# A change to a kernel

A Trainium2 kernel in raw Bass. Each change is traced through the code before it is run; then its result is given, and at the end why.

## The inputs

From the reference program:

~~~python
D_MODEL = 1024
BATCH = 1
SEQ = 256
DEPTH = 2
DEC_BATCH = 1
DEC_SEQ = 512
PAST_LEN = 128
N_MIXERS = 2
N_A_LAYERS = (DEPTH + 1) // 2
N_B_LAYERS = DEPTH // 2
HA = 16
Q_LORA = 384
KV_LORA = 256
DN = 64
DR = 32
DV = 64
ROPE_THETA_A = 10000.0
HB = 16
KVB = 8
HD = 128
ROPE_THETA_B = 10000.0
GRID_W = 64
N_EXPERTS = 16
EXPERT_FF = 1024
EC_CAPACITY_FACTOR = 2
Q_BLOCK = 128
RMS_EPS = 1e-6
kernel_name = "hybrid_mla_axialgqa_ec_moe_encoder"
_drawn_inputs = setup_inputs
def setup_inputs(seed: int = 0) -> dict:
    key = jax.random.key(seed)
    ks = jax.random.split(key, 24)
    def nrm(k, shape, scale):
        return jax.random.normal(k, shape, dtype=jnp.float32) * scale
    def gain(k, shape):
        return 1.0 + 0.01 * jax.random.normal(k, shape, dtype=jnp.float32)
    D = D_MODEL
    return {
        "x_prompt": nrm(ks[0], (BATCH, SEQ, D), 1.0),
        "x_sample": nrm(ks[1], (DEC_BATCH, DEC_SEQ, D), 1.0),
        "g_attn_a": gain(ks[2], (N_A_LAYERS, D)),
        "w_in_a": nrm(ks[3], (N_A_LAYERS, D, Q_LORA + KV_LORA + DR), D ** -0.5),
        "g_q_a": gain(ks[4], (N_A_LAYERS, Q_LORA)),
        "w_uq_a": nrm(ks[5], (N_A_LAYERS, Q_LORA, HA * (DN + DR)), Q_LORA ** -0.5),
        "g_kv_a": gain(ks[6], (N_A_LAYERS, KV_LORA)),
        "w_ukv_a": nrm(ks[7], (N_A_LAYERS, KV_LORA, HA * (DN + DV)), KV_LORA ** -0.5),
        "w_o_a": nrm(ks[8], (N_A_LAYERS, HA * DV, D), (HA * DV) ** -0.5),
        "g_attn_b": gain(ks[9], (N_B_LAYERS, D)),
        "w_qkv_b": nrm(ks[10], (N_B_LAYERS, D, (HB + 2 * KVB) * HD), D ** -0.5),
        "g_qn_b": gain(ks[11], (N_B_LAYERS, HD)),
        "g_kn_b": gain(ks[12], (N_B_LAYERS, HD)),
        "w_o_b": nrm(ks[13], (N_B_LAYERS, HB * HD, D), (HB * HD) ** -0.5),
        "g_ffn": gain(ks[14], (DEPTH, D)),
        "w_router": nrm(ks[15], (DEPTH, D, N_EXPERTS), D ** -0.5),
        "w_gate": nrm(ks[16], (DEPTH, N_EXPERTS, D, EXPERT_FF), D ** -0.5),
        "w_up": nrm(ks[17], (DEPTH, N_EXPERTS, D, EXPERT_FF), D ** -0.5),
        "w_down": nrm(ks[18], (DEPTH, N_EXPERTS, EXPERT_FF, D), EXPERT_FF ** -0.5),
        "g_final": gain(ks[19], (D,)),
    }
def setup_inputs(seed=0):
    import zlib
    import numpy as np
    out = dict(_drawn_inputs(seed))
    spreads = {}
    factors = {'g_attn_a': 7.171,
     'g_q_a': 8.0,
     'g_kv_a': 8.0,
     'g_attn_b': 8.0,
     'g_qn_b': 8.0,
     'g_kn_b': 8.0,
     'g_ffn': 3.274,
     'g_final': 5.678}
    for name, (base, spread) in spreads.items():
        noise = np.random.default_rng([zlib.crc32(name.encode()), seed]).standard_normal(out[name].shape)
        drawn = base * np.exp(spread * noise) if base else spread * noise
        out[name] = jnp.asarray(drawn.astype(out[name].dtype))
    for name, factor in factors.items():
        out[name] = (out[name] * factor).astype(out[name].dtype)
    return out
~~~

## The kernel

This version passes the check below. Parts that the changes do not touch are left out, as marked.

~~~python
from contextlib import ExitStack
import numpy as np
import concourse.bass as bass
from concourse import mybir
F32 = mybir.dt.float32
F32R = mybir.dt.float32r
U32 = mybir.dt.uint32
ALU = mybir.AluOpType
ACT = mybir.ActivationFunctionType
AX = mybir.AxisListType
P = 128
D = 1024
KD = D // P
PROMPT, SAMPLE = 256, 512
N = PROMPT + SAMPLE
TILES = N // P
PROMPT_TILES = PROMPT // P
EPS = 1e-6
HEADS = 16
GROUPS = HEADS // 2
Q_LORA, KV_LORA, DN, DR, DV = 384, 256, 64, 32, 64
KQ, KKV = Q_LORA // P, KV_LORA // P
W_IN = Q_LORA + KV_LORA + DR
ARENA_FREE_A = KD * W_IN + KQ * HEADS * (DN + DR) + KKV * HEADS * (DN + DV)
HD = 128
# ... lines 26 to 33 left out
UNITS = [(0, 0), (0, 1), (2, 0), (4, 0), (2, 1), (4, 1)]
NU = len(UNITS)
SLOTS = 12
SLOT = 2 * D
SPLITS = 4
def keys_of(unit):
    return (0, PROMPT_TILES) if UNITS[unit][0] < PROMPT_TILES else (PROMPT_TILES, TILES - PROMPT_TILES)
def wait(engine, semaphore, count):
    if isinstance(count, int) and count <= 0:
        return
    engine.wait_ge(semaphore, count)
class Space:
    def __init__(self, nc, stack, prefix):
        self.nc, self.stack, self.prefix, self.sems = nc, stack, prefix, []
    def sb(self, name, shape, dtype=F32):
        return self.stack.enter_context(self.nc.sbuf_tensor(self.prefix + name, shape, dtype))
    def psum(self, name, shape, dtype=F32):
        return self.stack.enter_context(self.nc.psum_tensor(self.prefix + "ps_" + name, shape, dtype))
    def sem(self, name):
        self.sems.append(self.nc.alloc_semaphore(self.prefix + name))
        return self.sems[-1]
# ... lines 55 to 57 left out
def token_rows(x_prompt, x_sample, t):
    if t < PROMPT_TILES:
        return x_prompt[0, t * P:(t + 1) * P, :]
    return x_sample[0, (t - PROMPT_TILES) * P:(t - PROMPT_TILES + 1) * P, :]
def row_broadcast(vector):
    return vector.partition_broadcast(P)
class InputNorm:
    def __init__(self, s, x_tile_of, gain_row, xnT, psum, x, xn, junk, gain, xnT_lo=None):
        self.x_tile_of, self.gain_row, self.xnT, self.ps = x_tile_of, gain_row, xnT, psum
        self.xnT_lo = xnT_lo
        self.x, self.xn, self.junk, self.gain = x, xn, junk, gain
        self.ssq = s.sb("norm_ssq", [P, TILES])
        self.mean = s.sb("norm_mean", [P, TILES])
        self.rstd = s.sb("norm_rstd", [P, TILES])
        self.x_landed = [s.sem("norm_x_landed0"), s.sem("norm_x_landed1")]
        self.gain_landed = s.sem("norm_gain_landed")
        self.ssq_ready = s.sem("norm_ssq_ready")
        self.mean_ready = s.sem("norm_mean_ready")
        self.rstd_ready = s.sem("norm_rstd_ready")
        self.xn_ready = s.sem("norm_xn_ready")
        self.turned = s.sem("norm_turned")
        self.copied_act = s.sem("norm_copied_act")
        self.copied_dve = s.sem("norm_copied_dve")
    def act_tile(self, act, t):
        act.wait_ge(self.x_landed[t % 2], 16 * (t // 2 + 1))
        wait(act, self.ssq_ready, t)
        act.activation(self.junk, self.x[:, t % 2, :], ACT.Square,
                       accum_out=self.ssq[:, t:t + 1]).then_inc(self.ssq_ready, 1)
    def act_copy(self, act, t):
        act.wait_ge(self.turned, t + 1)
        if self.xnT_lo is None:
            act.activation(self.xnT[:, 0:KD // 2, t * P:(t + 1) * P], self.ps[:, 0, :, :],
                           ACT.Copy).then_inc(self.copied_act, 1)
        else:
            act.activation(self.xnT[:, :, t * P:(t + 1) * P], self.ps[:, :, :, :].rearrange("p b k n -> p (b k) n"),
                           ACT.Copy).then_inc(self.copied_act, 1)
# ... lines 94 to 100 left out
    def dve_tile(self, dve, t):
# ... lines 102 to 105 left out
        wait(dve, self.turned, t - 1)
        dve.scalar_tensor_tensor(out=self.xn[:, t % 2, :], in0=self.x[:, t % 2, :],
                                 scalar=self.rstd[:, t:t + 1], in1=self.gain,
                                 op0=ALU.mult, op1=ALU.mult).then_inc(self.xn_ready, 1)
    def dve_copy(self, dve, t):
        if self.xnT_lo is None:
            dve.wait_ge(self.turned, t + 1)
            dve.tensor_copy(self.xnT[:, KD // 2:KD, t * P:(t + 1) * P],
                            self.ps[:, 1, :, :]).then_inc(self.copied_dve, 1)
        else:
            dve.wait_ge(self.copied_act, t + 1)
            at = slice(t * P, (t + 1) * P)
            dve.tensor_tensor(self.xnT_lo[:, :, at], self.ps[:, :, :, :].rearrange("p b k n -> p (b k) n"),
                              self.xnT[:, :, at], ALU.subtract).then_inc(self.copied_dve, 1)
    def pe_tile(self, pe, t, ident):
        pe.wait_ge(self.xn_ready, t + 1)
        wait(pe, self.copied_act, t)
        wait(pe, self.copied_dve, t)
        for k in range(KD):
# ... lines 125 to 138 stand in the diff
        self.rinv = s.sb("rinv", [P, 2, 2])
        self.scores_done = s.sem("scores_done")
        self.rowmax_done = s.sem("rowmax_done")
        self.negmax_done = s.sem("negmax_done")
        self.exp_done = s.sem("exp_done")
        self.turned = s.sem("probs_turned")
        self.copied_act = s.sem("probs_copied_act")
        self.copied_dve = s.sem("probs_copied_dve")
        self.rinv_done = s.sem("rinv_done")
        self.pv_done = s.sem("pv_done")
        self.out_done = s.sem("out_done")
        self.stored = [s.sem("stored0"), s.sem("stored1")]
    def pe_scores(self, pe, n, unit, qT, kT, q_index, k_index):
        wait(pe, self.exp_done, 2 * n - 2)
        key, nk = keys_of(unit)
        tile, _ = UNITS[unit]
        for j in range(2):
# ... lines 156 to 161 stand in the diff
        for j in range(2):
            pe.wait_ge(self.exp_done, 2 * n + j + 1)
            wait(pe, self.out_done, 2 * n - 1 + j)
            for k in range(nk):
                last = pe.transpose(self.T[:, j, k, :], self.probs[:, unit % 2, j, k * P:(k + 1) * P], ident)
            last.then_inc(self.turned, 1)
    def pe_pv(self, pe, n, unit, v_of):
        key, nk = keys_of(unit)
        for j in range(2):
            pe.wait_ge(self.copied_act if j == 0 else self.copied_dve, n + 1)
            for k in range(nk):
                last = pe.matmul(self.T[:, j, 0, 0:self.dv], self.probsT[:, j, k, :], v_of(key + k),
                                 start=(k == 0), stop=(k == nk - 1))
            last.then_inc(self.pv_done, 1)
    def act_exp(self, act, n, unit):
        _, nk = keys_of(unit)
        act.wait_ge(self.negmax_done, n + 1)
        wait(act, self.turned, 2 * n - 2)
        wait(act, self.rinv_done, n - 1)
        for j in range(2):
            act.activation(self.probs[:, unit % 2, j, 0:nk * P], self.S[:, unit % 2, j, 0:nk * P], ACT.Exp,
                           bias=self.negmax[:, unit % 2, j:j + 1], scale=self.scale,
                           accum_out=self.rowsum[:, unit % 2, j:j + 1]).then_inc(self.exp_done, 1)
    def act_copy(self, act, n, unit):
        _, nk = keys_of(unit)
        act.wait_ge(self.turned, 2 * n + 1)
        wait(act, self.pv_done, 2 * n - 1)
        act.activation(self.probsT[:, 0, 0:nk, :], self.T[:, 0, 0:nk, :], ACT.Copy).then_inc(self.copied_act, 1)
    def dve_max(self, dve, n, unit):
        _, nk = keys_of(unit)
        dve.wait_ge(self.scores_done, n + 1)
# ... lines 193 to 196 left out
        wait(dve, self.exp_done, 2 * n - 2)
        dve.tensor_scalar(self.negmax[:, unit % 2, :], self.rowmax[:, unit % 2, :], -self.scale, None,
                          ALU.mult).then_inc(self.negmax_done, 1)
    def dve_copy(self, dve, n, unit):
        _, nk = keys_of(unit)
        dve.wait_ge(self.turned, 2 * n + 2)
        wait(dve, self.pv_done, 2 * n)
        dve.tensor_copy(self.probsT[:, 1, 0:nk, :], self.T[:, 1, 0:nk, :]).then_inc(self.copied_dve, 1)
    def dve_rinv(self, dve, n, unit):
        dve.wait_ge(self.exp_done, 2 * n + 2)
        wait(dve, self.out_done, 2 * n)
        dve.reciprocal(self.rinv[:, unit % 2, :], self.rowsum[:, unit % 2, :]).then_inc(self.rinv_done, 1)
    def dve_out(self, dve, g, n, unit, slot, first):
        tile, head = UNITS[unit]
# ... lines 211 to 238 left out
def mla_block(nc, io, shared):
    with ExitStack() as stack:
        s = Space(nc, stack, "a_")
        arena = shared.raw.rearrange("p s n -> p (s n)")
        w_in = arena[:, 0:KD * W_IN].rearrange("p (k n) -> p k n", k=KD)
        at = KD * W_IN
        w_uq = arena[:, at:at + KQ * HEADS * (DN + DR)].rearrange("p (k n) -> p k n", k=KQ)
        at += KQ * HEADS * (DN + DR)
        w_ukv = arena[:, at:at + KKV * HEADS * (DN + DV)].rearrange("p (k n) -> p k n", k=KKV)
        w_ukv_heads = arena[:, at:at + KKV * HEADS * (DN + DV)].rearrange("p (k h n) -> p k h n", k=KKV, n=DN + DV)
        xnT = s.sb("xnT", [P, KD, N])
        c_norm = s.sb("c_norm", [P, 2, Q_LORA + KV_LORA])
        c_gain = s.sb("c_gain", [P, Q_LORA + KV_LORA])
        cT = s.sb("cT", [P, KQ + KKV, N])
        squares = s.sb("c_squares", [P, Q_LORA])
# ... lines 254 to 258 left out
        rope_T = s.sb("rope_T", [P, N])
        kr = s.sb("kr", [P, 2, 3, DR])
        qT = s.sb("qT", [DN + DR, 4, N])
        kT = s.sb("kT", [DN + DR, 4, N])
        V = s.sb("V", [P, 2, TILES, 2 * DV])
        stage_q = s.sb("stage_q", [P, 2, KQ, P])
# ... lines 265 to 271 stand in the diff
                         xn=core.probs.rearrange("p b j n -> p b (j n)"),
                         junk=core.probsT[:, :, :, :].rearrange("p j k n -> p (j k n)"),
                         gain=V[:, :, :, :].rearrange("p b t n -> p (b t n)")[:, 0:D])
        c_raw = core.out[:, :, :, :].rearrange("p b t n -> p b (t n)")[:, :, 0:W_IN]
        c_ps = core.S[:, 1, :, :]
        cT_ps = core.T
        w_in_landed, w_uq_landed, w_ukv_landed = s.sem("w_in_landed"), s.sem("w_uq_landed"), s.sem("w_ukv_landed")
        tables_landed = s.sem("tables_landed")
# ... lines 280 to 290 left out
        def _(sp):
# ... lines 292 to 296 left out
            sp.dma_start(c_gain[:, 0:Q_LORA], row_broadcast(io.g_q_a[0])).then_inc(tables_landed, 16)
            sp.dma_start(c_gain[:, Q_LORA:], row_broadcast(io.g_kv_a[0])).then_inc(tables_landed, 16)
            sp.dma_start(rope_tok[:, :, :, :], io.rope_a_tok).then_inc(tables_landed, 16)
            sp.dma_start(rope_T[2 * DR:, :], io.rope_a_T).then_inc(tables_landed, 16)
# ... lines 301 to 307 left out
            for slot in range(2):
                sp.wait_ge(core.stored[slot], 16 * GROUPS // 2)
        @block.gpsimd
        def _(pool):
# ... lines 312 to 321 left out
            def stage(g):
# ... lines 323 to 325 left out
                for h in range(2):
                    wait(pool, piece_done, NU * g - 2 + h)
                    at = (g * 2 + h) * (DN + DR)
# ... lines 329 to 331 left out
                    pool.tensor_copy(stage_q[:, h, :, DN + DR + DR // 2:],
                                     w_uq[:, :, bass.ds(at + DN, DR // 2)]).then_inc(q_staged, 1)
# ... lines 334 to 347 left out
        def _(act):
            def compressed(t):
# ... lines 350 to 353 left out
                act.activation(c_raw[:, t % 2, SAMPLE:], c_ps[:, 1, 0:W_IN - SAMPLE], ACT.Copy).then_inc(c_copied, 1)
# ... lines 355 to 361 left out
            def turned_c(t):
                act.wait_ge(cT_done, t + 1)
                act.activation(cT[:, 0:4, t * P:(t + 1) * P], cT_ps[:, 0, :, :], ACT.Copy)
                act.activation(cT[:, 4:5, t * P:(t + 1) * P], cT_ps[:, 1, 0:1, :], ACT.Copy).then_inc(cT_copied, 1)
            def piece(g, slot, p):
                act.wait_ge(piece_done, NU * g + p + 1)
                if not (isinstance(g, int) and g < 2):
                    act.wait_ge(core.scores_done, NU * g - NU)
                    act.wait_ge(core.pv_done, 2 * NU * g - 2 * NU)
                bank = core.proj[:, p % 2, :]
# ... lines 372 to 413 left out
        def _(dve):
            def compressed(t):
                raw = c_raw[:, t % 2, :]
                if t == 0:
                    dve.wait_ge(tables_landed, 64)
# ... lines 419 to 440 left out
            def piece(g, slot, p):
# ... lines 442 to 444 left out
                head = 0 if p in (0, 3) else 1
                bank = core.proj[:, p % 2, :]
# ... lines 447 to 458 left out
                if not (isinstance(g, int) and g < 2):
                    dve.wait_ge(core.scores_done, NU * g - NU)
# ... lines 461 to 490 left out
        def _(pe):
# ... lines 492 to 511 left out
            def queries(g, h, out, cols):
# ... lines 513 to 516 left out
            def keys(g, out, cols):
# ... lines 518 to 527 left out
            def piece(g, p):
# ... lines 529 to 531 left out
                bank = core.proj[:, p % 2, :]
# ... lines 533 to 547 left out
            def scores(g, slot, unit):
                tile, head = UNITS[unit]
# ... lines 550 to 560 left out
            pe.wait_ge(cT_copied, PROMPT_TILES)
# ... lines 562 to 569 left out
            def step(g, slot, first, last):
                for unit in range(NU):
                    n = g * NU + unit
                    _, head = UNITS[unit]
# ... lines 574 to 577 left out
                    core.pe_pv(pe, n, unit, lambda t: V[:, slot, t, head * DV:(head + 1) * DV])
                    if unit < NU - 2:
                        scores(g, slot, unit + 2)
                    elif not last:
# ... lines 582 to 584 left out
def gqa_block(nc, io, shared):
    with ExitStack() as stack:
        s = Space(nc, stack, "b_")
# ... lines 588 to 613 stand in the diff
                         xn=core.probs.rearrange("p b j n -> p b (j n)"),
# ... lines 615 to 637 stand in the diff
                sp.dma_start(dst[:, :, 3 * HD:],
                             src[:, :, bass.ds(g * HD + (HEADS + KV_HEADS) * HD, HD)]).then_inc(w_landed[h], 16)
# ... lines 640 to 658 stand in the diff
            with sp.Fori(1, GROUPS // 2 - 1) as i:
                step(i * 2, 0)
                step(i * 2 + 1, 1)
            sp.wait_ge(proj_done, NU * GROUPS)
            sp.dma_start(shared.w_o_b, io.w_o_b[0].rearrange("(k p) n -> p k n", p=P)).then_inc(shared.w_o_landed, 16)
            core.store(sp, GROUPS - 2, 0)
            core.store(sp, GROUPS - 1, 1)
            for slot in range(2):
                sp.wait_ge(core.stored[slot], 16 * GROUPS // 2)
        @block.gpsimd
        def _(pool):
            pool.memset(half[:, :], -0.5).then_inc(half_ready, 1)
            pool.wait_ge(half_ready, 1)
            def table(h):
                gain = gains[:, h // 2, :]
                pool.tensor_tensor(tables[:, :, 0, h, :], rope[:, :, 0, :],
                                   gain.unsqueeze(1).to_broadcast([P, TILES, HD]), ALU.mult).then_inc(tables_ready, 1)
                for axis in range(2):
                    for side in range(2):
                        at, other = axis * 64 + side * 32, axis * 64 + (1 - side) * 32
                        pool.tensor_tensor(tables[:, :, 1, h, at:at + 32], rope[:, :, 1, at:at + 32],
                                           gain[:, other:other + 32].unsqueeze(1).to_broadcast([P, TILES, 32]),
                                           ALU.mult).then_inc(tables_ready, 1)
            def tile(m, t):
                pool.wait_ge(mean_ready, m + 1)
                wait(pool, normed_ready, m)
                pool.tensor_tensor(rstd[:, t % 2, :], mean[:, t % 2, :], half[:, :], ALU.pow).then_inc(rstd_ready, 1)
                pool.wait_ge(rstd_ready, m + 1)
                wait(pool, qkT_done, m - 1)
# ... lines 688 to 691 left out
                wait(pool, roped_ready, m)
# ... lines 693 to 696 left out
            pool.wait_ge(tables_landed, 48)
# ... lines 698 to 701 left out
            pool.wait_ge(tables_ready, 5 * 3)
            for t in range(TILES):
                tile(t, t)
            with pool.Fori(1, GROUPS) as g:
                for t in range(TILES):
                    tile(g * NU + t, t)
        @block.scalar
        def _(act):
            def split_high(g, slot, h):
# ... lines 711 to 717 stand in the diff
                bank = core.proj[:, t % 2, :].rearrange("p (h n) -> p h n", h=4)
                act.wait_ge(proj_done, m + 1)
                wait(act, normed_ready, m - 1)
                act.activation(raw[:, t % 2, :, :], bank[:, 0:3, :], ACT.Copy).then_inc(raw_ready, 1)
                wait(act, ssq_ready, m)
                act.activation(squares, bank[:, 0:3, :], ACT.Square).then_inc(sq_ready, 1)
                if not (isinstance(g, int) and g < 2):
                    act.wait_ge(core.pv_done, 2 * NU * g - 2 * NU)
                act.activation(V[:, slot, t, :], bank[:, 3, :], ACT.Copy).then_inc(v_ready, 1)
            def turned(g, slot, t, banks):
                m = g * NU + t
                bank = banks[:, t % 2, :].rearrange("p (h n) -> p h n", h=4)
# ... lines 730 to 737 stand in the diff
                if i < TILES:
                    norm.act_copy(act, i)
                if i == 0:
# ... lines 741 to 746 left out
                if i >= 3:
                    turned(0, 0, i - 3, first_turns)
# ... lines 749 to 751 left out
            def step(g, slot, first, last):
                for unit in range(NU):
                    n = g * NU + unit
                    core.act_copy(act, n, unit)
                    if unit == 0:
# ... lines 757 to 759 left out
                        turned(g, slot, TILES - 1, core.proj)
                        continue
                    if not (last and unit == NU - 1):
                        core.act_exp(act, n + 1, (unit + 1) % NU)
# ... lines 764 to 777 stand in the diff
                wait(dve, mean_ready, m - 1)
                dve.tensor_reduce(ssq[:, t % 2, :], squares, AX.X, ALU.add).then_inc(ssq_ready, 1)
                dve.wait_ge(ssq_ready, m + 1)
                wait(dve, rstd_ready, m - 1)
                dve.tensor_scalar(mean[:, t % 2, :], ssq[:, t % 2, :], 1.0 / HD, EPS,
                                  ALU.mult, ALU.add).then_inc(mean_ready, 1)
            def rotate(m, t):
                dve.wait_ge(normed_ready, m + 1)
                wait(dve, roped_ready, m)
                a = normed[:, t % 2, :, :].rearrange("p h (x s n) -> p (h x) s n", x=2, s=2)
                c = crossed[:, :, :].rearrange("p h (x s n) -> p (h x) s n", x=2, s=2)
                sin = tables[:, t, 1, :, :].rearrange("p h (x s n) -> p (h x) s n", x=2, s=2)
                for side in range(2):
                    dve.tensor_tensor(c[:, :, side, :], a[:, :, 1 - side, :], sin[:, :, side, :],
                                      ALU.mult).then_inc(crossed_ready, 1)
                dve.wait_ge(crossed_ready, 2 * m + 2)
# ... lines 794 to 799 stand in the diff
                    norm.dve_tile(dve, i + 1)
                if i < TILES:
                    norm.dve_copy(dve, i)
                if i == 0:
                    split_low(0, 0, 0)
                    split_low(0, 0, 1)
                if 1 <= i <= TILES:
# ... lines 807 to 812 stand in the diff
            core.dve_max(dve, 1, 1)
            def step(g, slot, first, last):
                for unit in range(NU):
# ... lines 816 to 819 left out
                        rotate(g * NU + TILES - 1, TILES - 1)
                    elif not last:
                        rotate(g * NU + NU + unit - 1, unit - 1)
# ... lines 823 to 831 stand in the diff
        def _(pe):
            def project(g, slot, t):
                m = g * NU + t
                if isinstance(g, int) and g == 0:
                    pe.wait_ge(norm.copied_act, t + 1)
# ... lines 837 to 843 stand in the diff
                        pe.wait_ge(w_split, g * 2 + k // HALF_K + 1)
                    pe.matmul(out, xnT[:, k, at], w_hi[:, slot, k, :], start=(k == 0), stop=False)
                    pe.matmul(out, xnT[:, k, at], w_lo[:, slot, k, :], start=False, stop=False)
                    last = pe.matmul(out, xnT_lo[:, k, at], w_hi[:, slot, k, :], start=False, stop=(k == KD - 1))
                last.then_inc(proj_done, 1)
            def turn(g, t, banks):
# ... lines 850 to 856 stand in the diff
                    last = pe.transpose(banks[:, t % 2, h * HD:(h + 1) * HD], normed[:, t % 2, h, :],
                                        shared.ident[:, :])
# ... lines 859 to 867 stand in the diff
                if 1 <= i <= TILES:
# ... lines 869 to 875 stand in the diff
                for unit in range(NU):
                    n = g * NU + unit
                    core.pe_turn(pe, n, unit, shared.ident[:, :])
# ... lines 879 to 881 left out
                    if unit == 0:
                        turn(g, TILES - 1, core.proj)
                    elif not last:
                        turn(g + 1, unit - 1, core.proj)
                    if unit < NU - 2:
                        scores(g, slot, unit + 2)
                    elif not last:
# ... lines 889 to 891 left out
def output_block(nc, io, shared, layer):
    with ExitStack() as stack:
        s = Space(nc, stack, f"o{layer}_")
        o_dram, w_o = (io.o_a, shared.w_o_a) if layer == 0 else (io.o_b, shared.w_o_b)
        KO = o_dram.shape[1] // P
# ... lines 897 to 900 left out
        w_lo = shared.over_raw(nc, f"o{layer}_w_lo", [P, KO, D], SLOTS - KO // 2)
# ... lines 902 to 909 left out
        junk = s.sb("squares", [P, D])
        gain = s.sb("gain", [P, D])
        w_r = s.sb("w_router", [P, KD, EXPERTS])
        ssq, mean, rstd = s.sb("ssq", [P, TILES]), s.sb("mean", [P, TILES]), s.sb("rstd", [P, TILES])
        half = s.sb("minus_half", [P, 1])
        logits = s.sb("logits", [P, TILES, EXPERTS])
        top = s.sb("top", [P, TILES])
# ... lines 917 to 932 left out
        TILES_OF = [slice(PROMPT_TILES, TILES), slice(0, PROMPT_TILES)]
        COUNT_OF = [SAMPLE_TILES, PROMPT_TILES]
        PLACES_OF = [slice(0, CAP_S), slice(CAP_S, CAP)]
# ... lines 936 to 938 left out
        small_landed, w_high, w_split = s.sem("small_landed"), s.sem("w_high"), s.sem("w_split")
# ... lines 940 to 942 left out
        ssq_ready, half_ready, mean_ready, rstd_ready = s.sem("ssq"), s.sem("half"), s.sem("mean"), s.sem("rstd")
# ... lines 944 to 951 left out
        def w_hi(k):
            return w_hi_own[:, k % KD, :] if k >= KO - KD else w_hi_raw[:, k, :]
        @block.sync
        def _(sp):
# ... lines 956 to 1009 left out
        def _(pool):
            pool.memset(half[:, :], -0.5).then_inc(half_ready, 1)
            pool.wait_ge(half_ready, 1)
            for i in range(TILES):
# ... lines 1014 to 1017 left out
                pool.tensor_tensor(rstd[:, i:i + 1], mean[:, i:i + 1], half[:, :], ALU.pow).then_inc(rstd_ready, 1)
        @block.scalar
        def _(act):
            def split_high(k):
                act.activation(w_hi(k), w_o[:, k, :], ACT.Copy).then_inc(w_high, 1)
            def copy_oT(i):
                for h in range(HALVES):
                    act.wait_ge(oT_done, HALVES * i + h + 1)
                    wait(act, y_done, 2 * i - 2)
                    act.activation(oT_hi[:, i % 2, h * KD:(h + 1) * KD, :],
                                   oT_ps[:, :, :, :].rearrange("p b k n -> p (b k) n"), ACT.Copy).then_inc(oT_high, 1)
# ... lines 1029 to 1053 left out
        def _(dve):
# ... lines 1055 to 1057 left out
            def low_oT(i):
                for h in range(HALVES):
                    at = slice(h * KD, (h + 1) * KD)
# ... lines 1061 to 1086 left out
            def softmax(part):
                at, count, step = TILES_OF[part], COUNT_OF[part], 4 * part
# ... lines 1089 to 1096 left out
            def softmax_end(part):
                at, count, step = TILES_OF[part], COUNT_OF[part], 4 * part
# ... lines 1099 to 1109 left out
            def choose(part, r):
                first = PLACES_OF[part].start + 8 * r
                at, open_ = slice(first, first + 8), work[part][:, :]
# ... lines 1113 to 1118 left out
            def list_choices(part):
                at = PLACES_OF[part]
# ... lines 1121 to 1166 left out
        def _(pe):
# ... lines 1168 to 1175 left out
            def project(i, part):
                if part == 0:
                    pe.wait_ge(oT_split, HALVES * (i + 1))
                for n in range(2):
# ... lines 1180 to 1182 left out
                    for k in range(part * KO // 4, (part + 1) * KO // 4):
                        if i == 0:
                            pe.wait_ge(w_split, k + 1)
                        high, low = oT_hi[:, i % 2, k, :], oT_lo[:, i % 2, k, :]
# ... lines 1187 to 1240 left out
def moe_block(nc, io, shared, layer):
    with ExitStack() as stack:
        s = Space(nc, stack, f"m{layer}_")
        raw = shared.raw
        hi = s.sb("w_hi", [P, SPLITS, 2, D], F32R)
        lo = s.sb("w_lo", [P, SPLITS, 2, D], F32R)
# ... lines 1247 to 1283 left out
        def _(sp):
# ... lines 1285 to 1306 left out
        def _(pool):
# ... lines 1308 to 1342 left out
        def _(act):
            def high(q, split, slot, landed):
# ... lines 1345 to 1348 left out
            def turned(dst, n):
                act.wait_ge(T_done, n)
                act.activation(dst, T_ps[:, :, 0:CAP], ACT.Copy).then_inc(T_hi, 1)
# ... lines 1352 to 1355 left out
            def down_out(e, done):
                act.wait_ge(split_used, done)
                wait(act, scattered, e * 16)
                act.activation(ye[:, :], down_ps[:, :], ACT.Copy,
                               scale=shared.gate_of[:, bass.ds(e, 1)]).then_inc(ye_ready, 1)
# ... lines 1361 to 1383 left out
        def _(dve):
            def low(q, split, slot):
# ... lines 1386 to 1390 left out
            def turned(dst, high_part, n):
                dve.wait_ge(T_hi, n)
                dve.tensor_tensor(dst, T_ps[:, :, 0:CAP], high_part, ALU.subtract).then_inc(T_lo, 1)
# ... lines 1394 to 1410 left out
        def _(pe):
# ... lines 1412 to 1463 left out
def final_block(nc, io, shared):
    with ExitStack() as stack:
# ... lines 1466 to 1469 left out
        ssq, mean, rstd = s.sb("ssq", [P, TILES]), s.sb("mean", [P, TILES]), s.sb("rstd", [P, TILES])
# ... lines 1471 to 1476 left out
        def _(sp):
# ... lines 1478 to 1485 left out
        def _(act):
# ... lines 1487 to 1490 left out
        def _(pool):
# ... lines 1492 to 1500 left out
        def _(dve):
# ... lines 1502 to 1507 left out
class Tensors:
    def __init__(self, t):
        self.x_prompt, self.x_sample, self.g_attn_a = t["x_prompt"], t["x_sample"], t["g_attn_a"]
        self.w_in_a, self.g_q_a, self.w_uq_a = t["w_in_a"], t["g_q_a"], t["w_uq_a"]
        self.g_kv_a, self.w_ukv_a, self.w_o_a = t["g_kv_a"], t["w_ukv_a"], t["w_o_a"]
        self.g_attn_b, self.w_qkv_b, self.g_qn_b = t["g_attn_b"], t["w_qkv_b"], t["g_qn_b"]
        self.g_kn_b, self.w_o_b, self.g_ffn = t["g_kn_b"], t["w_o_b"], t["g_ffn"]
        self.w_router, self.w_gate, self.w_up = t["w_router"], t["w_gate"], t["w_up"]
        self.w_down, self.g_final, self.rope_a_tok = t["w_down"], t["g_final"], t["rope_a_tok"]
        self.rope_a_T, self.rope_b, self.ident = t["rope_a_T"], t["rope_b"], t["ident"]
        self.y_prompt, self.y_sample, self.acc = t["y_prompt"], t["y_sample"], t["acc"]
        self.xn, self.o_a, self.o_b = t["xn"], t["o_a"], t["o_b"]
class Shared:
    def __init__(self, nc, stack, io):
        s = Space(nc, stack, "s_")
        self.io = io
        self.raw = s.sb("raw", [P, SLOTS, SLOT])
        self.raw_at = nc.sbuf_base - SLOTS * SLOT * 4
        self.ident = s.sb("ident", [P, P])
        self.row_of = s.sb("row_of", [CAP, EXPERTS], U32)
        self.gate_of = s.sb("gate_of", [CAP, EXPERTS])
        self.ident_landed = s.sem("ident_landed")
        self.w_o_landed = s.sem("w_o_landed")
        self.lists_ready = s.sem("lists_ready")
        self.landed = [s.sem(f"landed{j}") for j in range(SLOTS)]
        arena = self.raw.rearrange("p s n -> p (s n)")
        self.w_o_a = arena[:, (SLOTS - 4) * SLOT:].rearrange("p (k n) -> p k n", n=D)
        self.w_o_b = arena[:, (SLOTS - 8) * SLOT:].rearrange("p (k n) -> p k n", n=D)
    def over_raw(self, nc, name, shape, first_slot):
        return nc.alloc_sbuf_tensor_at(name, shape, F32R, offset=self.raw_at + first_slot * SLOT * 4)
# ... lines 1538 to 1543 left out
        shared = Shared(nc, stack, io)
# ... lines 1545 to 1551 left out
def rope_constants():
# ... lines 1553 to 1560 left out
    turned = np.concatenate([ca.T, sa.T], 0)
# ... lines 1562 to 1570 left out
def kernel(**inputs):
# ... lines 1572 to 1574 left out
    arrays, io = {}, {}
# ... lines 1576 to 1578 left out
        io[name] = nc.dram_tensor(f"in_{name}", a.shape, mybir.dt.from_np(a.dtype), kind="ExternalInput").ap()
    for name, rows in (("y_prompt", PROMPT), ("y_sample", SAMPLE)):
        io[name] = nc.dram_tensor(f"out_{name}", (1, rows, D), F32, kind="ExternalOutput").ap()
    io["acc"] = nc.dram_tensor("acc", (N, D), F32, kind="Internal").ap()
    io["xn"] = nc.dram_tensor("xn", (N, D), F32, kind="Internal").ap()
    io["o_a"] = nc.dram_tensor("o_a", (N, HEADS * DV), F32, kind="Internal").ap()
    io["o_b"] = nc.dram_tensor("o_b", (N, HEADS * HD), F32, kind="Internal").ap()
# ... lines 1586 to 1588 left out
~~~

## The check

Each version is built for the chip and then run in the instruction-level simulator with its race detector on. The run must end, and the outputs must be finite and agree with the reference within bounds. A version can fail by a data race, a semaphore race, a deadlock, NaN or inf, wrong values, a read of memory that it has not written, or a refusal by the build. The simulator fills memory that was never written with NaN and refuses most reads of bytes that still belong to an earlier tile. The race detector takes semaphore waits and drains, with what follows from them, as order. Queue order serves between TensorE's matmuls and transposes, except in the row-tile case below; on another engine it does not order a compute instruction's write after an earlier compute instruction's read, whatever the distance. It also counts as data races, when nothing orders them, two engines on one PSUM bank and 32-partition quadrant, reads included; two matmuls from different row tiles of one tiling mode into one bank and quadrant; and two Pool instructions in which different Q7 cores both read or both write the same 16 partitions, the cores being counted from each operand's start partition. A wait on an engine's compute instruction covers its earlier compute instructions. Most reads of SBUF or PSUM bytes last written under another tensor's name are refused, padding included.

## Change 1, to the kernel above

~~~diff
--- before.py
+++ after.py
@@ -125,14 +125,14 @@
             last = pe.transpose(self.ps[:, k // 4, k % 4, :], self.xn[:, t % 2, k * P:(k + 1) * P], ident)
         last.then_inc(self.turned, 1)
 class Core:
-    def __init__(self, s, dk, dv, scale, o_dram, probs):
+    def __init__(self, s, dk, dv, scale, o_dram, probs, probsT, out):
         self.dk, self.dv, self.scale, self.o_dram = dk, dv, scale, o_dram
         self.S = s.psum("scores", [P, 2, 2, SAMPLE])
         self.T = s.psum("probsT", [P, 2, 4, P])
         self.proj = s.psum("projected", [P, 2, SAMPLE])
         self.probs = probs
-        self.probsT = s.sb("probsT_sb", [P, 2, 4, P])
-        self.out = s.sb("out", [P, 2, TILES, 2 * dv])
+        self.probsT = probsT
+        self.out = out
         self.rowmax = s.sb("rowmax", [P, 2, 2])
         self.negmax = s.sb("negmax", [P, 2, 2])
         self.rowsum = s.sb("rowsum", [P, 2, 2])
@@ -156,6 +156,18 @@
             last = pe.matmul(self.S[:, unit % 2, j, 0:nk * P],
                              qT[0:self.dk, q_index, (tile + j) * P:(tile + j + 1) * P],
                              kT[0:self.dk, k_index, key * P:(key + nk) * P], start=True, stop=True)
+        last.then_inc(self.scores_done, 1)
+    def pe_scores_of_parts(self, pe, n, unit, high, low, q_index, k_index):
+        wait(pe, self.exp_done, 2 * n - 2)
+        key, nk = keys_of(unit)
+        tile, _ = UNITS[unit]
+        keys = slice(key * P, (key + nk) * P)
+        for j in range(2):
+            queries, out = slice((tile + j) * P, (tile + j + 1) * P), self.S[:, unit % 2, j, 0:nk * P]
+            pe.matmul(out, high[0:self.dk, q_index, queries], high[0:self.dk, k_index, keys], start=True, stop=False)
+            pe.matmul(out, high[0:self.dk, q_index, queries], low[0:self.dk, k_index, keys], start=False, stop=False)
+            last = pe.matmul(out, low[0:self.dk, q_index, queries], high[0:self.dk, k_index, keys],
+                             start=False, stop=True)
         last.then_inc(self.scores_done, 1)
     def pe_turn(self, pe, n, unit, ident):
         _, nk = keys_of(unit)
@@ -265,7 +277,8 @@
         stage_k = s.sb("stage_k", [P, KKV, P])
         qr = s.sb("qr", [DN + DR, 2, SAMPLE])
         core = Core(s, DN + DR, DV, (DN + DR) ** -0.5, io.o_a.rearrange("(t p) n -> p t n", p=P),
-                    s.sb("probs", [P, 2, 2, SAMPLE]))
+                    s.sb("probs", [P, 2, 2, SAMPLE]), s.sb("probsT_sb", [P, 2, 4, P]),
+                    s.sb("out", [P, 2, TILES, 2 * DV]))
         norm = InputNorm(s, lambda t: token_rows(io.x_prompt, io.x_sample, t), row_broadcast(io.g_attn_a[0]),
                          xnT, core.S[:, 0, :, :].rearrange("p b (k n) -> p b k n", n=P),
                          x=arena[:, ARENA_FREE_A:ARENA_FREE_A + 2 * D].rearrange("p (b n) -> p b n", b=2),
@@ -588,26 +601,33 @@
         arena = shared.raw.rearrange("p s n -> p (s n)")
         W = 4 * HD
         HALF_K = KD // 2
-        w_raw = arena[:, 0:KD * W].rearrange("p (b k n) -> p b k n", b=2, k=HALF_K)
-        w_hi = shared.over_raw(nc, "b_w_hi", [P, 2, KD, W], 4)
-        w_lo = shared.over_raw(nc, "b_w_lo", [P, 2, KD, W], 8)
-        squares = arena[:, KD * W:KD * W + 3 * HD].rearrange("p (h n) -> p h n", h=3)
-        straight = arena[:, KD * W + 3 * HD:KD * W + 6 * HD].rearrange("p (h n) -> p h n", h=3)
-        crossed = arena[:, KD * W + 6 * HD:KD * W + 9 * HD].rearrange("p (h n) -> p h n", h=3)
-        raw = arena[:, KD * W + 9 * HD:KD * W + 15 * HD].rearrange("p (b h n) -> p b h n", b=2, h=3)
-        probs = arena[:, KD * W + 15 * HD:KD * W + 15 * HD + 4 * SAMPLE].rearrange("p (b j n) -> p b j n", b=2, j=2)
+        w_raw = arena[:, 4 * SLOT:8 * SLOT].rearrange("p (b k n) -> p b k n", b=2, k=KD)
+        w_lo = shared.over_raw(nc, "b_w_lo", [P, 2, KD, W], 4)
+        w_hi = shared.over_raw(nc, "b_w_hi", [P, 2, KD, W], 8)
+        rope = arena[:, 6 * SLOT:6 * SLOT + TILES * 2 * HD].rearrange("p (t a n) -> p t a n", a=2, n=HD)
+        gains = arena[:, 7 * SLOT:7 * SLOT + 2 * HD].rearrange("p (g n) -> p g n", g=2)
+        squares = arena[:, 0:3 * HD].rearrange("p (h n) -> p h n", h=3)
+        straight = arena[:, 3 * HD:6 * HD].rearrange("p (h n) -> p h n", h=3)
+        crossed = arena[:, 6 * HD:9 * HD].rearrange("p (h n) -> p h n", h=3)
+        raw = arena[:, 9 * HD:15 * HD].rearrange("p (b h n) -> p b h n", b=2, h=3)
+        at = 15 * HD
+        probs = arena[:, at:at + 4 * SAMPLE].rearrange("p (b j n) -> p b j n", b=2, j=2)
+        at += 4 * SAMPLE
+        probsT = arena[:, at:at + 2 * SAMPLE].rearrange("p (j k n) -> p j k n", j=2, n=P)
+        at += 2 * SAMPLE
+        out_flat = arena[:, at:at + 4 * TILES * HD]
+        at += 4 * TILES * HD
+        ssq, mean, rstd = (arena[:, at + 6 * i:at + 6 * i + 6].rearrange("p (b h) -> p b h", b=2) for i in range(3))
         xnT = s.sb("xnT", [P, KD, N], F32R)
         xnT_lo = s.sb("xnT_lo", [P, KD, N], F32R)
         tables = s.sb("tables", [P, TILES, 2, 3, HD])
         half = s.sb("minus_half", [P, 3])
-        ssq = s.sb("ssq", [P, 2, 3])
-        mean = s.sb("mean", [P, 2, 3])
-        rstd = s.sb("rstd", [P, 2, 3])
         normed = s.sb("normed", [P, 2, 3, HD])
-        qkT = s.sb("qkT", [P, 2, 3, N])
+        qkT_hi = s.sb("qkT_hi", [P, 2, 3, N], F32R)
+        qkT_lo = s.sb("qkT_lo", [P, 2, 3, N], F32R)
         V = s.sb("V", [P, 2, TILES, HD])
-        core = Core(s, HD, HD, HD ** -0.5, io.o_b.rearrange("(t p) n -> p t n", p=P), probs)
-        out_flat = core.out[:, :, :, :].rearrange("p b t n -> p (b t n)")
+        core = Core(s, HD, HD, HD ** -0.5, io.o_b.rearrange("(t p) n -> p t n", p=P), probs, probsT,
+                    out_flat.rearrange("p (b t n) -> p b t n", b=2, t=TILES))
         norm = InputNorm(s, lambda t: io.acc[t * P:(t + 1) * P, :], row_broadcast(io.g_attn_b[0]), xnT,
                          core.S[:, 0, :, :].rearrange("p b (k n) -> p b k n", n=P),
                          x=out_flat[:, 0:2 * D].rearrange("p (b n) -> p b n", b=2),
@@ -615,23 +635,22 @@
                          junk=core.probsT[:, :, :, :].rearrange("p j k n -> p (j k n)"),
                          gain=out_flat[:, 2 * D:3 * D], xnT_lo=xnT_lo)
         first_turns = core.T[:, :, :, :].rearrange("p b k n -> p b (k n)")
-        rope = qkT[:, 1, 0:2, :].rearrange("p h (t a n) -> p (h t) a n", a=2, n=HD)
-        gains = qkT[:, 1, 2, 0:2 * HD].rearrange("p (g n) -> p g n", g=2)
         w_landed = [s.sem("w_landed0"), s.sem("w_landed1")]
         tables_landed, tables_parts, tables_ready = s.sem("tables_landed"), s.sem("tables_parts"), s.sem("tables_ready")
         half_ready, w_high, w_split = s.sem("half_ready"), s.sem("w_high"), s.sem("w_split")
         proj_done, raw_ready, v_ready, sq_ready = s.sem("proj_done"), s.sem("raw_ready"), s.sem("v_ready"), s.sem("sq_ready")
         ssq_ready, mean_ready, rstd_ready = s.sem("ssq_ready"), s.sem("mean_ready"), s.sem("rstd_ready")
         normed_ready, straight_ready, crossed_ready = s.sem("normed_ready"), s.sem("straight_ready"), s.sem("crossed_ready")
-        roped_ready, qkT_done, qkT_copied = s.sem("roped_ready"), s.sem("qkT_done"), s.sem("qkT_copied")
+        roped_ready, qkT_done = s.sem("roped_ready"), s.sem("qkT_done")
+        qkT_high, qkT_split = s.sem("qkT_high"), s.sem("qkT_split")
         block = stack.enter_context(nc.Block())
         @block.sync
         def _(sp):
-            def weights(g, h):
-                if not (isinstance(g, int) and g == 0):
-                    sp.wait_ge(w_split, g * 2 - 1 + h)
+            def weights(g, slot, h):
+                if not (isinstance(g, int) and g < 2):
+                    sp.wait_ge(proj_done, g * NU - NU)
                 src = io.w_qkv_b[0].rearrange("(h k p) n -> h p k n", h=2, p=P)[h]
-                dst = w_raw[:, h]
+                dst = w_raw[:, slot, h * HALF_K:(h + 1) * HALF_K, :]
                 sp.dma_start(dst[:, :, 0:2 * HD], src[:, :, bass.ds(g * 2 * HD, 2 * HD)]).then_inc(w_landed[h], 16)
                 sp.dma_start(dst[:, :, 2 * HD:3 * HD],
                              src[:, :, bass.ds(g * HD + HEADS * HD, HD)]).then_inc(w_landed[h], 16)
@@ -640,19 +659,20 @@
             for t in range(2):
                 sp.dma_start(norm.x[:, t % 2, :], norm.x_tile_of(t)).then_inc(norm.x_landed[t], 16)
             sp.dma_start(norm.gain, norm.gain_row).then_inc(norm.gain_landed, 16)
-            weights(0, 0)
-            weights(0, 1)
-            sp.dma_start(rope[:, :, :, :], io.rope_b).then_inc(tables_landed, 16)
+            weights(0, 0, 0)
+            weights(0, 0, 1)
+            sp.dma_start(rope, io.rope_b).then_inc(tables_landed, 16)
             sp.dma_start(gains[:, 0, :], row_broadcast(io.g_qn_b[0])).then_inc(tables_landed, 16)
             sp.dma_start(gains[:, 1, :], row_broadcast(io.g_kn_b[0])).then_inc(tables_landed, 16)
             for t in range(2, TILES):
                 sp.wait_ge(norm.xn_ready, t - 1)
                 sp.dma_start(norm.x[:, t % 2, :], norm.x_tile_of(t)).then_inc(norm.x_landed[t % 2], 16)
-            weights(1, 0)
-            weights(1, 1)
+            sp.wait_ge(tables_ready, 15)
+            weights(1, 1, 0)
+            weights(1, 1, 1)
             def step(g, slot):
-                weights(g + 2, 0)
-                weights(g + 2, 1)
+                weights(g + 2, slot, 0)
+                weights(g + 2, slot, 1)
                 core.store(sp, g, slot)
             step(0, 0)
             step(1, 1)
@@ -711,7 +731,7 @@
                 act.wait_ge(w_landed[h], g * 48 + 48)
                 if not (isinstance(g, int) and g < 2):
                     act.wait_ge(proj_done, g * NU - NU)
-                act.activation(w_hi[:, slot, h * HALF_K:(h + 1) * HALF_K, :], w_raw[:, h],
+                act.activation(w_hi[:, slot, h * HALF_K:(h + 1) * HALF_K, :], w_raw[:, slot, h * HALF_K:(h + 1) * HALF_K, :],
                                ACT.Copy).then_inc(w_high, 1)
             def projected(g, slot, t):
                 m = g * NU + t
@@ -730,8 +750,8 @@
                 act.wait_ge(qkT_done, m + 1)
                 if not (isinstance(g, int) and g < 2):
                     act.wait_ge(core.scores_done, NU * g - NU)
-                act.activation(qkT[:, slot, :, t * P:(t + 1) * P], bank[:, 0:3, :],
-                               ACT.Copy).then_inc(qkT_copied, 1)
+                act.activation(qkT_hi[:, slot, :, t * P:(t + 1) * P], bank[:, 0:3, :],
+                               ACT.Copy).then_inc(qkT_high, 1)
             norm.act_tile(act, 0)
             norm.act_tile(act, 1)
             for i in range(TILES + 2):
@@ -764,14 +784,15 @@
                     if not last:
                         projected(g + 1, 1 - slot, unit)
                         turned(g + 1, 1 - slot, unit - 1, core.proj)
-                    if unit in (1, 4) and not (isinstance(g, int) and g >= GROUPS - 2):
+                    if unit in (2, 4) and not (isinstance(g, int) and g >= GROUPS - 2):
                         split_high(g + 2, slot, unit // 4)
             loop_groups_but_two(act, step)
         @block.vector
         def _(dve):
             def split_low(g, slot, h):
                 dve.wait_ge(w_high, g * 2 + h + 1)
-                dve.tensor_tensor(w_lo[:, slot, h * HALF_K:(h + 1) * HALF_K, :], w_raw[:, h],
+                dve.tensor_tensor(w_lo[:, slot, h * HALF_K:(h + 1) * HALF_K, :],
+                                  w_raw[:, slot, h * HALF_K:(h + 1) * HALF_K, :],
                                   w_hi[:, slot, h * HALF_K:(h + 1) * HALF_K, :], ALU.subtract).then_inc(w_split, 1)
             def squared(m, t):
                 dve.wait_ge(sq_ready, m + 1)
@@ -794,6 +815,13 @@
                 dve.wait_ge(straight_ready, m + 1)
                 dve.tensor_tensor(normed[:, t % 2, :, :], straight[:, :, :], crossed[:, :, :],
                                   ALU.add).then_inc(roped_ready, 1)
+            def turned(g, slot, t, banks):
+                m = g * NU + t
+                at = slice(t * P, (t + 1) * P)
+                bank = banks[:, t % 2, :].rearrange("p (h n) -> p h n", h=4)
+                dve.wait_ge(qkT_high, m + 1)
+                dve.tensor_tensor(qkT_lo[:, slot, :, at], bank[:, 0:3, :], qkT_hi[:, slot, :, at],
+                                  ALU.subtract).then_inc(qkT_split, 1)
             norm.dve_tile(dve, 0)
             for i in range(TILES + 2):
                 if i + 1 < TILES:
@@ -807,6 +835,8 @@
                     squared(i - 1, i - 1)
                 if 2 <= i < TILES + 1:
                     rotate(i - 2, i - 2)
+                if i >= 3:
+                    turned(0, 0, i - 3, first_turns)
                 if i >= TILES:
                     split_low(1, 1, i - TILES)
             core.dve_max(dve, 0, 0)
@@ -823,9 +853,13 @@
                     if not last:
                         squared(g * NU + NU + unit, unit)
                     core.dve_out(dve, g, n, unit, slot, first or (isinstance(g, int) and g < 2))
+                    if unit == 0:
+                        turned(g, slot, TILES - 1, core.proj)
+                    elif not last:
+                        turned(g + 1, 1 - slot, unit - 1, core.proj)
                     if not (last and unit >= NU - 2):
                         core.dve_max(dve, n + 2, (unit + 2) % NU)
-                    if unit in (1, 4) and not (isinstance(g, int) and g >= GROUPS - 2):
+                    if unit in (2, 4) and not (isinstance(g, int) and g >= GROUPS - 2):
                         split_low(g + 2, slot, unit // 4)
             loop_groups_but_two(dve, step)
         @block.tensor
@@ -837,7 +871,7 @@
                     pe.wait_ge(norm.copied_dve, t + 1)
                     wait(pe, v_ready, m - 1)
                 else:
-                    pe.wait_ge(qkT_copied, m - 1)
+                    pe.wait_ge(qkT_split, m - 1)
                 at, out = slice(t * P, (t + 1) * P), core.proj[:, t % 2, :]
                 for k in range(KD):
                     if t == 0 and k % HALF_K == 0:
@@ -850,7 +884,7 @@
                 m = g * NU + t
                 pe.wait_ge(roped_ready, m + 1)
                 if banks is first_turns:
-                    wait(pe, qkT_copied, m - 1)
+                    wait(pe, qkT_split, m - 1)
                 else:
                     pe.wait_ge(v_ready, m + 1)
                 for h in range(3):
@@ -859,9 +893,9 @@
                 last.then_inc(qkT_done, 1)
             def scores(g, slot, unit):
                 tile, head = UNITS[unit]
-                pe.wait_ge(qkT_copied, g * NU + (2 if tile < PROMPT_TILES else TILES))
-                both = qkT[:, slot, :, :]
-                core.pe_scores(pe, g * NU + unit, unit, both, both, head, 2)
+                pe.wait_ge(qkT_split, g * NU + (2 if tile < PROMPT_TILES else TILES))
+                core.pe_scores_of_parts(pe, g * NU + unit, unit, qkT_hi[:, slot, :, :], qkT_lo[:, slot, :, :],
+                                        head, 2)
             for i in range(TILES + 2):
                 if i < TILES:
                     norm.pe_tile(pe, i, shared.ident[:, :])
@@ -869,7 +903,7 @@
                     project(0, 0, i - 1)
                 if i >= 3:
                     turn(0, i - 3, first_turns)
-            pe.wait_ge(qkT_copied, TILES - 1)
+            pe.wait_ge(qkT_split, TILES - 1)
             scores(0, 0, 0)
             scores(0, 0, 1)
             def step(g, slot, first, last):
~~~

### Trace

1. Hunks, in order.
 - `Core` takes `probsT` and `out` from its caller.
 - `pe_scores_of_parts` is new: three matmuls per score block into `S`.
 - `mla_block` passes the same two buffers as fresh `s.sb` tensors.
 - `gqa_block` moves its arena layout. `w_raw` gets a slot per group parity, `w_lo` goes to slots 4-8 and `w_hi` to 8-12. `rope` and `gains` go into slots 6 and 7; `probsT`, `out` and the statistics go into the arena; `qkT` becomes `qkT_hi`/`qkT_lo` in F32R.
 - Semaphore `qkT_copied` becomes `qkT_high` plus `qkT_split`.
 - `weights(g, slot, h)` replaces its wait on `w_split` with one on `proj_done`, for g >= 2 only. A `tables_ready` wait is added before group 1.
 - ACT and DVE splits index `w_raw` by slot and move from unit 1 to unit 2. DVE gains `turned`. PE waits move to `qkT_split`.

2. Arena layout. `SLOT` is 2048 floats. `w_raw` spans 8192..16384 and holds 2*8*512 = 8192 floats, which fits. Low part: 15*128 = 1920, `probs` to 3968, `probsT` (1024) to 4992, `out` (4*6*128 = 3072) to 8064, three statistics of 6 to 8082. This stays below 8192, where `w_raw` starts. `norm.x` uses `out_flat` 0..2048 and its gain 2048..3072, exactly the size. No overlap.

3. Does `w_lo` over the bytes of `w_raw` break anything? Both have shape (2, 8, 512) from slot 4, so `w_lo[:, slot, k]` lies exactly on `w_raw[:, slot, k]`. `split_low` subtracts `w_hi` in place, element onto the same element. The Trainium skill's vector page warns about shifted overlap in the 2-port modes, but `tensor_tensor` has none of these and the overlap here has no shift. ACT reads `w_raw` before it increments `w_high`, and `split_low` waits `w_high`. Reads under the `raw` name follow a DMA under that name; PE reads `w_lo` after `w_split`. Sound.

4. `rope` at 12288..13824 and `gains` at 14336..14592 lie in `w_raw` slot 1. Group 1's DMA overwrites them. `sp.wait_ge(tables_ready, 15)` comes first, and `table(h)` increments 1+4 times for three h, so 15 means that every table product is done. Group 0 occupies slot 0 only (8192..12288). Closed by that wait.

5. `weights(g, ...)` for g >= 2 overwrites `w_lo` of group g-2. The wait `proj_done >= g*NU - NU` equals (g-1)*6, all projections of groups 0..g-2. For g = 2 that is 6, group 0 finished. The matmuls waited on `w_split`, which followed both reads of `w_raw`. The destination bytes are therefore free.

6. The removed wait `w_split >= g*2 - 1 + h` also did something else: it held the next group's DMAs until the previous group's landing count had been consumed. Each `w_landed[h]` gets 3*16 = 48 per group, and `split_high` waits `w_landed[h] >= g*48 + 48`. Can a later group's increments now meet an earlier group's wait?

7. Group 0 against group 1. ACT waits 48; `weights(1, 1, h)` follows SP's last loop trip, `norm.xn_ready >= 4` at t = 5. That increment is `dve_tile(3)`, issued at DVE trip i = 2, after `split_low(0,0,0)` and `split_low(0,0,1)` in trip 0. Those waited `w_high`, which followed the 48. Group 0's waits are over before group 1 is issued.

8. Group 1 against group 2. After `weights(1, 1, 0)` and `weights(1, 1, 1)`, SP runs `step(0, 0)`, whose first line is `weights(g + 2, slot, 0)`, that is `weights(2, 0, 0)`. Its only wait is `proj_done >= 6`. The sixth increment is `project(0, 0, 5)` at PE trip i = 6. For m = 5 it waits `copied_dve` and `wait(pe, v_ready, m - 1)` = 4; ACT's fourth `v_ready` comes from `projected(0, 0, 3)`. `w_split` is awaited there only when `t == 0`, with values 1 and 2, both group 0.

9. Does that chain pass through group 1's landing? Group 1's `split_low(1, 1, i - TILES)` sits at DVE trips i = 6 and 7, after `dve_copy(5)` at i = 5, on which PE's projection depends. The ACT line that issues `split_high(1, 1, ...)` is left out. It must read `w_landed >= 96`, and no printed line makes `proj_done` 6 depend on it or on w_split 3 or 4. A `split_high(1, ...)` placed early in ACT's prologue, before the copies feeding tile 5, could order it; the printed DVE trips i >= TILES speak for the tail instead.

10. With that, all three group 2 DMAs on `w_landed[0]` may be issued while group 1's three are in flight, and ACT's wait for 96 can be filled by a mixture. The DMA page of the Trainium skill warns about precisely this: two in-flight DMAs sharing a semaphore may satisfy the earlier wait through the later one's engine completions, and one issuing queue does not give FIFO completion. Both `w_landed[0]` and `w_landed[1]` are affected. The consequence is also a possible read of `w_raw` slot 1 before it has landed.

11. Later groups: `weights(g+3)` follows `core.store(sp, g, slot)`, whose body is left out but has to follow group g's outputs. `split_low(g+2, slot, 1)` at unit 4 precedes `dve_out` of unit 5 on DVE, so completion of group g's output covers group g+2's consumption. The fault is confined to the second and third groups, where no store stands between.

12. Remaining: qk parts. ACT writes `qkT_hi` after `scores_done >= NU*g - NU`; DVE writes `qkT_lo` only after `qkT_high >= m + 1`, so the older scores are finished. DVE reads one PSUM input and one SBUF input, a legal form, and `qkT_high` separates ACT and DVE on the bank. PE reuses the `proj` bank after `qkT_split >= m - 1`, two tiles back. Prologue: five `turned` calls give 5 = `TILES - 1`, the value PE awaits before `T` is reused.

13. Deadlock through DVE `turned`? At unit u it follows `dve_out(n)`, needing `pe_pv(n)`, then `qkT_high` from `turn(g+1, u-1)`, which PE issues after `pe_pv` and before `scores(unit+2)`. `dve_max(n+2)` stands after it on DVE, matching PE's order. No cycle shows. The three matmuls use `start` once and `stop` once per bank and all operands are F32R.

14. Weighing. Layout, in-place split, tables and qk parts hold. The fault met first is the shared `w_landed` count: group 2's increments are unordered with the wait for 96, in the prologue. A data race on `w_raw` slot 1 is its consequence. The forecast is a semaphore race; the left-out placement of ACT's group 1 split is the main doubt.

Verdict before the run: it fails with a semaphore race (chance of passing: 12 in 100).

### Result

The version was refused by the build.

~~~text
AssertionError: ran out of SBUF while allocating tensor b_norm_rstd (dt.float32[128, 6]); need 24B, have 8B (base=229336, top=229344)
  line 1582, in build: gqa_block(nc, io, shared)
  line 631, in gqa_block: norm = InputNorm(s, lambda t: io.acc[t * P:(t + 1) * P, :], row_broadcast(io.g_attn_b[0]), xnT,
  line 71, in __init__: self.rstd = s.sb("norm_rstd", [P, TILES])
  line 49, in sb: return self.stack.enter_context(self.nc.sbuf_tensor(self.prefix + name, shape, dtype))
~~~

## Trying a fix

The build needs 24B for `b_norm_rstd` and has 8B, 229344 - 229336, so it is 16B short. The change keeps `V`, `tables` and both `xnT` parts as fresh tensors and replaces `qkT` (2 * 3 * 768 floats, 18432B) by `qkT_hi` and `qkT_lo`, 36864B; what it moves into the arena saves slightly too little. The repair has to make room for `b_norm_rstd` below the top. The norm's own `rstd` is placed in the arena: the low arena ends at 8064 + 18 = 8082, `w_raw` starts at 8192, and six floats end at 8088. `mla_block` keeps its allocation. Step 10 of the trace names a second fault, never reached: group 2's increments of `w_landed` are unordered with the wait for 96. The removed `w_split` wait is put back beside `proj_done`, which the new layout still needs.

~~~diff
--- before.py
+++ after.py
@@ -69,5 +69,5 @@
         self.ssq = s.sb("norm_ssq", [P, TILES])
         self.mean = s.sb("norm_mean", [P, TILES])
-        self.rstd = s.sb("norm_rstd", [P, TILES])
+        self.rstd = s.sb("norm_rstd", [P, TILES]) if xnT_lo is None else s.norm_rstd
         self.x_landed = [s.sem("norm_x_landed0"), s.sem("norm_x_landed1")]
         self.gain_landed = s.sem("norm_gain_landed")
@@ -622,4 +622,5 @@
         xnT_lo = s.sb("xnT_lo", [P, KD, N], F32R)
         tables = s.sb("tables", [P, TILES, 2, 3, HD])
+        s.norm_rstd = arena[:, at + 18:at + 18 + TILES]
         half = s.sb("minus_half", [P, 3])
         normed = s.sb("normed", [P, 2, 3, HD])
@@ -650,4 +651,5 @@
                 if not (isinstance(g, int) and g < 2):
                     sp.wait_ge(proj_done, g * NU - NU)
+                    sp.wait_ge(w_split, g * 2 - 1 + h)
                 src = io.w_qkv_b[0].rearrange("(h k p) n -> h p k n", h=2, p=P)[h]
                 dst = w_raw[:, slot, h * HALF_K:(h + 1) * HALF_K, :]
~~~

`norm_rstd` was the last printed allocation of `gqa_block`, so 8B stay free and the build should pass; the six floats at 8082 meet no other view. For group 2 the new waits are 3 and 4, met by group 1's splits, which need nothing later from SP, so no deadlock follows and `w_landed` is ordered. The main risk is a race that the refused build hid, in the in-place split or the new DVE `turned`, whose neighbouring lines are partly left out. Chance of passing: 76 in 100.

The patched version passed the check.

The run confirms that the patched version passes the build and the check; it was not run on a chip. Moving `norm_rstd` cures the shortage and keeps the change's layout. `ssq` or `mean` of `InputNorm` could have moved instead. "The removed `w_split` wait is put back" is true only for g >= 2. Its need rests on a left-out ACT line and was not tested alone. It gives up group 2's loads beginning before group 1's splits.

## Why change 1 failed

The rule that decides the case comes from the message: an allocation must end at or below the top. Moving `probsT_sb` (4096 B), `out` (12288 B) and the three statistics (72 B) returns 16456 B against 18432 B of growth, a net 1976 B. By these sizes the earlier kernel had about 1960 B spare after this tensor, and that margin protected it.

On a chip. The build refuses this version, so no program exists and nothing reaches a chip.

The trace in hindsight. Step 2 is true as far as it goes but stopped short: it summed only the arena ("This stays below 8192, where `w_raw` starts") and left out the tensors outside it. Step 14 then said "Layout, in-place split, tables and qk parts hold", which is false of the layout as a whole, and its "The fault met first is the shared `w_landed` count" is false too, since the build stops before any semaphore is run. The growth from `qkT_lo = s.sb("qkT_lo", [P, 2, 3, N], F32R)` was never weighed against the moved buffers.

The printed shapes up to `norm_mean` sum to 98944 B for `Shared` and 113788 B for `gqa_block`. With the 16 KiB descriptor scratch of the Trainium skill's SBUF page that is 229116 B, against 229376 B for 224 KiB. That is close enough to make a refusal a real possibility, though the last 220 B, and a top 32 B below 229376, appear only in the message.

The race on `w_landed` in steps 6 to 10 is a separate matter, not run here because the build stopped. In the patched version group 2's increments follow group 1's splits, so they cannot meet the wait for 96. That the checker would have reported the race without the added wait is likely, not shown.

To carry over. When a change doubles a buffer and moves others into an existing arena to pay for it, add up every tensor still allocated outside the arena, in bytes per partition and down to the small statistics. A layout that fits inside the arena says nothing about that total.
